# S5 phase-angle table: its doubling recursion moved out of the parameter set-up and spread over the first FFN's gate/up loop

A Trainium2 kernel in Tile, reviewed for correctness before it was run.

## The reference

~~~python
import math
import jax
import jax.numpy as jnp
from jax import lax
import numpy as np
D_MODEL = 1024
BATCH = 1
SEQ = 1024
DEPTH = 2
CHUNK = 64
Q_BLOCK = 128
N_MIXERS = 2
N_HEADS = 16
HEAD_DIM = 64
D_ATT = N_HEADS * HEAD_DIM
SSM_GROUP = 16
D_SSM = D_MODEL
N_GROUPS = D_SSM // SSM_GROUP
STATE = 64
_FF_RAW = -(-8 * D_MODEL // 3)
D_FF = -(-_FF_RAW // 256) * 256
N_FOX = (DEPTH + 1) // 2
N_S5 = DEPTH // 2
EPS = 1e-6
DT_MIN = 1e-3
DT_MAX = 1e-1
kernel_name = 'hybrid_fox_s5_sandwich_trunk'
def rmsnorm(x, gain):
    xf = x.astype(jnp.float32)
    y = xf * lax.rsqrt(jnp.mean(xf * xf, axis=-1, keepdims=True) + EPS)
    return (y * gain.astype(jnp.float32)).astype(x.dtype)
def fox_mixer(h, w_in, b_f, q_gain, k_gain, w_out):
    bsz, seq_len, _ = h.shape
    proj = h @ w_in
    q = proj[..., :D_ATT]
    k = proj[..., D_ATT:2 * D_ATT]
    v = proj[..., 2 * D_ATT:3 * D_ATT]
    gate = proj[..., 3 * D_ATT:4 * D_ATT]
    f_logit = proj[..., 4 * D_ATT:]
    def heads(t):
        return t.reshape(bsz, seq_len, N_HEADS, HEAD_DIM).transpose(0, 2, 1, 3)
    q = rmsnorm(heads(q), q_gain)
    k = rmsnorm(heads(k), k_gain)
    v = heads(v)
    log_f = jax.nn.log_sigmoid(f_logit.astype(jnp.float32) + b_f.astype(jnp.float32))
    c = jnp.cumsum(log_f, axis=1).transpose(0, 2, 1)
    scale = HEAD_DIM ** -0.5
    outs = []
    for blk in range(seq_len // Q_BLOCK):
        q0 = blk * Q_BLOCK
        k_end = q0 + Q_BLOCK
        qb = q[:, :, q0:k_end]
        kb = k[:, :, :k_end]
        vb = v[:, :, :k_end]
        s = jnp.einsum('bhqd,bhkd->bhqk', qb, kb).astype(jnp.float32) * scale
        s = s + c[:, :, q0:k_end, None] - c[:, :, None, :k_end]
        q_pos = q0 + jnp.arange(Q_BLOCK)
        mask = q_pos[:, None] >= jnp.arange(k_end)[None, :]
        s = jnp.where(mask, s, -jnp.inf)
        p = jax.nn.softmax(s, axis=-1).astype(vb.dtype)
        outs.append(jnp.einsum('bhqk,bhkd->bhqd', p, vb))
    o = jnp.concatenate(outs, axis=2)
    o = o.transpose(0, 2, 1, 3).reshape(bsz, seq_len, D_ATT)
    o = o * jax.nn.sigmoid(gate)
    return o @ w_out
def _complex_linear_combine(e1, e2):
    a1r, a1i, b1r, b1i = e1
    a2r, a2i, b2r, b2i = e2
    return (a2r * a1r - a2i * a1i,
            a2r * a1i + a2i * a1r,
            a2r * b1r - a2i * b1i + b2r,
            a2r * b1i + a2i * b1r + b2i)
def s5_mixer(h, w_in, log_dt, lam_re, lam_im, b_re, b_im, c_re, c_im, d_skip, w_glu, w_out):
    f32 = jnp.float32
    bsz, seq_len, _ = h.shape
    u = (h @ w_in).astype(f32)
    lam_re = lam_re.astype(f32)
    lam_im = lam_im.astype(f32)
    dt = jnp.exp(log_dt.astype(f32))[:, None]
    mag = jnp.exp(lam_re * dt)
    a_re = mag * jnp.cos(lam_im * dt)
    a_im = mag * jnp.sin(lam_im * dt)
    den = lam_re * lam_re + lam_im * lam_im
    n_re = a_re - 1.0
    z_re = (n_re * lam_re + a_im * lam_im) / den
    z_im = (a_im * lam_re - n_re * lam_im) / den
    b_re = b_re.astype(f32)
    b_im = b_im.astype(f32)
    bb_re = z_re[..., None] * b_re - z_im[..., None] * b_im
    bb_im = z_re[..., None] * b_im + z_im[..., None] * b_re
    c_re = c_re.astype(f32)
    c_im = c_im.astype(f32)
    n_chunks = seq_len // CHUNK
    u_chunks = u.reshape(bsz, n_chunks, CHUNK, N_GROUPS, SSM_GROUP).transpose(1, 0, 2, 3, 4)
    def step(carry, u_c):
        s_re, s_im = carry
        bu_re = jnp.einsum('gpc,bkgc->bkgp', bb_re, u_c)
        bu_im = jnp.einsum('gpc,bkgc->bkgp', bb_im, u_c)
        bu_re = bu_re.at[:, 0].add(a_re * s_re - a_im * s_im)
        bu_im = bu_im.at[:, 0].add(a_re * s_im + a_im * s_re)
        a_seq_re = jnp.broadcast_to(a_re, bu_re.shape)
        a_seq_im = jnp.broadcast_to(a_im, bu_im.shape)
        _, _, x_re, x_im = lax.associative_scan(
            _complex_linear_combine, (a_seq_re, a_seq_im, bu_re, bu_im), axis=1)
        y = (jnp.einsum('gcp,bkgp->bkgc', c_re, x_re)
             - jnp.einsum('gcp,bkgp->bkgc', c_im, x_im))
        return (x_re[:, -1], x_im[:, -1]), y
    init = (jnp.zeros((bsz, N_GROUPS, STATE), f32), jnp.zeros((bsz, N_GROUPS, STATE), f32))
    _, y = lax.scan(step, init, u_chunks)
    y = y.transpose(1, 0, 2, 3, 4).reshape(bsz, seq_len, D_SSM)
    y = y + d_skip.astype(f32) * u
    y = jax.nn.gelu(y).astype(h.dtype)
    y = y * jax.nn.sigmoid(y @ w_glu)
    return y @ w_out
def swiglu(h, w_gate, w_up, w_down):
    return (jax.nn.silu(h @ w_gate) * (h @ w_up)) @ w_down
def setup_inputs(seed: int = 0) -> dict:
    key = jax.random.key(seed)
    ks = jax.random.split(key, 24)
    f32 = jnp.float32
    def nrm(k, shape, scale):
        return jax.random.normal(k, shape, f32) * scale
    def gain(k, shape):
        return 1.0 + 0.02 * jax.random.normal(k, shape, f32)
    x = jax.random.normal(ks[0], (BATCH, SEQ, D_MODEL), f32)
    fox_w_in = nrm(ks[1], (N_FOX, D_MODEL, 4 * D_ATT + N_HEADS), D_MODEL ** -0.5)
    fox_b_f = jax.random.uniform(ks[2], (N_FOX, N_HEADS), f32, minval=1.0, maxval=5.0)
    fox_q_gain = gain(ks[3], (N_FOX, HEAD_DIM))
    fox_k_gain = gain(ks[4], (N_FOX, HEAD_DIM))
    fox_w_out = nrm(ks[5], (N_FOX, D_ATT, D_MODEL), D_ATT ** -0.5)
    s5_w_in = nrm(ks[6], (N_S5, D_MODEL, D_SSM), D_MODEL ** -0.5)
    s5_log_dt = jax.random.uniform(ks[7], (N_S5, N_GROUPS), f32,
                                   minval=math.log(DT_MIN), maxval=math.log(DT_MAX))
    s5_lam_re = -0.5 + 0.01 * jax.random.normal(ks[8], (N_S5, N_GROUPS, STATE), f32)
    s5_lam_im = (math.pi * jnp.arange(STATE, dtype=f32)
                 + 0.01 * jax.random.normal(ks[9], (N_S5, N_GROUPS, STATE), f32))
    s5_b_re = nrm(ks[10], (N_S5, N_GROUPS, STATE, SSM_GROUP), (2 * SSM_GROUP) ** -0.5)
    s5_b_im = nrm(ks[11], (N_S5, N_GROUPS, STATE, SSM_GROUP), (2 * SSM_GROUP) ** -0.5)
    s5_c_re = nrm(ks[12], (N_S5, N_GROUPS, SSM_GROUP, STATE), (2 * STATE) ** -0.5)
    s5_c_im = nrm(ks[13], (N_S5, N_GROUPS, SSM_GROUP, STATE), (2 * STATE) ** -0.5)
    s5_d = nrm(ks[14], (N_S5, D_SSM), 1.0)
    s5_w_glu = nrm(ks[15], (N_S5, D_SSM, D_SSM), D_SSM ** -0.5)
    s5_w_out = nrm(ks[16], (N_S5, D_SSM, D_MODEL), D_SSM ** -0.5)
    mix_pre_gain = gain(ks[17], (DEPTH, D_MODEL))
    mix_post_gain = gain(ks[18], (DEPTH, D_MODEL))
    ffn_pre_gain = gain(ks[19], (DEPTH, D_MODEL))
    ffn_post_gain = gain(ks[20], (DEPTH, D_MODEL))
    ffn_w_gate = nrm(ks[21], (DEPTH, D_MODEL, D_FF), D_MODEL ** -0.5)
    ffn_w_up = nrm(ks[22], (DEPTH, D_MODEL, D_FF), D_MODEL ** -0.5)
    ffn_w_down = nrm(ks[23], (DEPTH, D_FF, D_MODEL), D_FF ** -0.5)
    return {
        'x': x,
        'fox_w_in': fox_w_in, 'fox_b_f': fox_b_f, 'fox_q_gain': fox_q_gain,
        'fox_k_gain': fox_k_gain, 'fox_w_out': fox_w_out,
        's5_w_in': s5_w_in, 's5_log_dt': s5_log_dt, 's5_lam_re': s5_lam_re,
        's5_lam_im': s5_lam_im, 's5_b_re': s5_b_re, 's5_b_im': s5_b_im,
        's5_c_re': s5_c_re, 's5_c_im': s5_c_im, 's5_d': s5_d,
        's5_w_glu': s5_w_glu, 's5_w_out': s5_w_out,
        'mix_pre_gain': mix_pre_gain, 'mix_post_gain': mix_post_gain,
        'ffn_pre_gain': ffn_pre_gain, 'ffn_post_gain': ffn_post_gain,
        'ffn_w_gate': ffn_w_gate, 'ffn_w_up': ffn_w_up, 'ffn_w_down': ffn_w_down,
    }
def reference(x, fox_w_in, fox_b_f, fox_q_gain, fox_k_gain, fox_w_out,
              s5_w_in, s5_log_dt, s5_lam_re, s5_lam_im, s5_b_re, s5_b_im,
              s5_c_re, s5_c_im, s5_d, s5_w_glu, s5_w_out,
              mix_pre_gain, mix_post_gain, ffn_pre_gain, ffn_post_gain,
              ffn_w_gate, ffn_w_up, ffn_w_down):
    for i in range(DEPTH):
        j = i // N_MIXERS
        h = rmsnorm(x, mix_pre_gain[i])
        if i % N_MIXERS == 0:
            m = fox_mixer(h, fox_w_in[j], fox_b_f[j], fox_q_gain[j], fox_k_gain[j], fox_w_out[j])
        else:
            m = s5_mixer(h, s5_w_in[j], s5_log_dt[j], s5_lam_re[j], s5_lam_im[j],
                         s5_b_re[j], s5_b_im[j], s5_c_re[j], s5_c_im[j], s5_d[j],
                         s5_w_glu[j], s5_w_out[j])
        x = x + rmsnorm(m, mix_post_gain[i])
        h = rmsnorm(x, ffn_pre_gain[i])
        x = x + rmsnorm(swiglu(h, ffn_w_gate[i], ffn_w_up[i], ffn_w_down[i]), ffn_post_gain[i])
    return x
_drawn_inputs = setup_inputs
def setup_inputs(seed=0):
    import zlib
    import numpy as np
    out = dict(_drawn_inputs(seed))
    spreads = {}
    factors = {'fox_q_gain': 3.186,
     'fox_k_gain': 4.082,
     's5_lam_re': 200.0,
     'mix_post_gain': 2.681,
     'ffn_post_gain': 3.657,
     's5_log_dt': 36.656,
     's5_lam_im': 34.912,
     's5_b_re': 48.368,
     's5_b_im': 48.448,
     's5_c_re': 48.544,
     's5_c_im': 48.632}
    for name, (base, spread) in spreads.items():
        noise = np.random.default_rng([zlib.crc32(name.encode()), seed]).standard_normal(out[name].shape)
        drawn = base * np.exp(spread * noise) if base else spread * noise
        out[name] = jnp.asarray(drawn.astype(out[name].dtype))
    for name, factor in factors.items():
        out[name] = (out[name] * factor).astype(out[name].dtype)
    return out
~~~

## The kernel before

This version passed the check below.

Parts that the change does not touch are left out, as marked.

~~~python
import math
from contextlib import ExitStack, nullcontext
import concourse.bass as bass
import concourse.tile as tile
from concourse import mybir
from concourse.masks import make_identity
from concourse._compat import with_exitstack
F32 = mybir.dt.float32
F32R = mybir.dt.float32r
AF = mybir.ActivationFunctionType
ALU = mybir.AluOpType
P = 128
D = 1024
NT = 8
NH = 16
HD = 64
FF = 2816
NF = FF // P
EPS = 1e-6
FAR = 1e30
NPG = 38
LNEXP = 'natural_log_exp_and_others'
MAGIC = 1.5 * 2.0 ** 23
PROJ = (0, 1)
AHEAD = 30
GP = 0
AX = 1.0
PTB = (2,)
PVB = (3,)
def f32(ap):
    return ap.bitcast(F32)
class Rings:
# ... lines 33 to 40 left out
    def __call__(self, ring, shape=(P, D), dt=F32):
# ... lines 42 to 45 left out
        return self.pool.tile(list(shape), dt, tag=f"p{pg}", name=f"{ring}_{self.uid}")
# ... lines 47 to 51 left out
class Operands:
    def __init__(self, T):
        self.T, self.F = T, {}
        self.tiles = {n: T.hp.tile([P, 2, 4, 512], F32R, tag="H", name=T.nm(n)) for n in ("B11", "B21", "B22", "T1")}
# ... lines 56 to 63 left out
    def put(self, xn, tb, banks):
        T, nc = self.T, self.T.nc
        V = nc.vector
# ... lines 67 to 83 left out
    def late(self, n):
        V, F = self.T.nc.vector, self.F
# ... lines 86 to 103 left out
def weave(*streams):
    st = [[g, 0.0, max(t, 1e-6)] for g, t in streams]
    while st:
        s = min(st, key=lambda e: e[1] / e[2])
        try:
            s[1] += next(s[0])
        except StopIteration:
            st.remove(s)
# ... lines 112 to 117 left out
class Trunk:
    def __init__(self, ctx, tc, A, out):
        self.tc, self.nc, self.A, self.out = tc, tc.nc, A, out
        nc = self.nc
        mk = lambda name, bufs, **k: ctx.enter_context(tc.tile_pool(name=name, bufs=bufs, **k))
# ... lines 123 to 127 left out
        self.ps = mk("ps", 1, space=bass.MemoryType.PSUM).tile([P, 8 * 512], F32, name="ps")
# ... lines 129 to 135 left out
        self.ident = c.tile([P, P], F32, name="ident")
        make_identity(nc, self.ident)
        nc.scalar.preload_act_table_set("sqrt_and_others")
        self.eps = c.tile([P, 1], F32, name="eps")
        nc.vector.memset(self.eps, EPS)
        self.one = c.tile([P, 1], F32, name="one")
# ... lines 142 to 166 left out
    def small(self, name, shape=(P, 1)):
        return self.sm.tile(list(shape), F32, tag=name, name=self.nm(name))
    def dram(self, name, shape):
        return self.dr.tile(list(shape), F32, tag=name, name=name)
# ... lines 171 to 174 left out
    def _load(self, i):
        if i < len(self.W) and i == len(self.loaded) and self.W[i][3] in self.done:
            src, shape = self.W[i][:2]
            raw = self.R(self.W[i][5] if len(self.W[i]) > 5 else "raw", shape)
            self.sp = self.nc.sync.dma_start(raw, src)
            self.loaded.append(raw)
    def _cut(self, i):
        if i < len(self.W) and i == len(self.cut) and self.W[i][4] in self.done:
            self._load(i)
            src, shape, rings = self.W[i][:3]
# ... lines 185 to 223 left out
    def new_hT(self):
        return [tuple(self.hp.tile([P, 8, 512], F32R, tag="H", name=self.nm("hT")) for _ in range(2))
                for _ in range(2)]
    def rstd(self, src, junk, part=None, out=None):
        nc = self.nc
        V = nc.vector
# ... lines 230 to 233 left out
        self.sqrt = nc.scalar.activation(rt, ss, AF.Sqrt, bias=b, scale=1.0 / D)
        v, t, rr = self.small("vv"), self.small("tt"), self.small("rr") if out is None else out
        V.tensor_scalar(v, ss, -0.5 / D, h, op0=ALU.mult, op1=ALU.add)
        V.reciprocal(rr, rt)
# ... lines 238 to 240 left out
    def halfsum(self, junk, src, names=None):
        s = slice(0, 512)
        t = [self.small(f"sp{i}") if names is None else self.sq.tile([P, 1], F32, tag=f"{names}{i}", name=self.nm("sq"))
# ... lines 244 to 276 left out
    def fox_setup(self):
        nc, A, c = self.nc, self.A, self.cst
        self.bones = c.tile([P, P], F32R, name="bones")
# ... lines 280 to 282 left out
        self.cmask = c.tile([P, P], F32, name="cmask")
# ... lines 284 to 287 left out
        for nm_, s in (("fox_q_gain", -HD ** -0.5), ("fox_k_gain", 1.0)):
            t = c.tile([P, 1], F32, name=nm_ + "c")
# ... lines 290 to 295 left out
        self.bf = c.tile([NH, 1], F32, name="bf")
# ... lines 297 to 324 left out
    def forget_sum(self):
# ... lines 326 to 329 left out
        nc.scalar.activation(t1, t1, AF.Ln, bias=self.one[0:NH])
        nc.vector.scalar_tensor_tensor(t1, z, 0.0, t1, op0=ALU.min, op1=ALU.subtract)
        nc.vector.tensor_tensor_scan(z, ones, t1, 0.0, op0=ALU.mult, op1=ALU.add)
        nc.sync.dma_start(self.csum, z)
    def quarter(self, ps, w, hT, c):
# ... lines 335 to 337 left out
        for n, (a, b) in enumerate(((wh, h), (wl, h), (wh, l))):
            for k in range(8):
                self.nc.tensor.matmul(ps[:, s], a[:, k, :], b[:, k, s], start=n == k == 0, stop=n == 2 and k == 7)
            yield 0.9
    def qk_first(self, ws, hT, sts, begin):
# ... lines 343 to 345 left out
        for p, w in zip(ps, ws):
            run(self.quarter(p, w, hT, 0))
            next(begin)
        for p, w, st in zip(ps, ws, sts):
            yield from self.quarter(p, w, hT, 1)
# ... lines 351 to 357 left out
    def qk_out(self, ps, hf, st):
        nc = self.nc
        X, Y = st[hf] = self.R("pt", (P, 2, 512)), self.R("pt", (P, 2, 512), F32R)
# ... lines 361 to 365 left out
    def qk_norm(self, which, hf, st):
        nc = self.nc
        X, Y = st[hf]
# ... lines 369 to 466 left out
    def attend(self, c, o):
# ... lines 468 to 473 left out
        def scores(h, qb):
# ... lines 475 to 481 left out
            for c0 in range(0, nk, 512):
                c1 = min(c0 + 512, nk)
                nc.tensor.matmul(ps[:, c0:c1], qh[:, qs], k[:, c0:c1], start=True, stop=False)
                nc.tensor.matmul(ps[:, c0:c1], ql[:, qs], k[:, c0:c1], start=False, stop=True)
            with self.tc.high_priority(AHEAD):
                m = self.small("mx")
                nc.vector.tensor_tensor_reduce(out=ps[:, :nk], in0=ps[:, :nk], in1=An[h][:, :nk], op0=ALU.add, op1=ALU.min,
                                               scale=1.0, scalar=3e38, accum_out=m)
            p = Pt[h, qb] = self.R("Pt")
# ... lines 491 to 506 left out
        def transposes(h, qb):
# ... lines 508 to 512 left out
            for g in range(0, qb + 1, 4):
                n = min(4, qb + 1 - g)
                if g:
                    yield 0.11 * 4
# ... lines 517 to 523 left out
        def values(h, j):
            h2, vt = h % 2, c[h // 2]["v"]
            if h2 == 0 and j == 3:
                o[h // 2] = self.R("o")
            r = slice(h2 * 64, h2 * 64 + 64)
# ... lines 529 to 538 left out
            if j % 2 == 0:
                d = o[h // 2][r, (j // 2) * 512:(j // 2) * 512 + 512]
                nc.scalar.copy(d, pv[h][64 - h2 * 64:128 - h2 * 64])
                nc.vector.tensor_add(d, d, pv[h][r])
                if j == 0 and h < NH - 1 and (h2 or h == NH - 2):
                    s = slice(0, P if h2 else HD)
                    nc.gpsimd.tensor_mul(o[h // 2][s], o[h // 2][s], ri.pop(h // 2)[s])
        load_bias(0)
        for i in range(len(units) + 3):
            hp = min(i, len(units) - 1) // 16
            if i < len(units):
                h, qb = units[i]
                if qb == 7:
                    yield 0.0, hp
                scores(h, qb)
                if qb == 2 and h + 1 < NH:
                    load_bias(h + 1)
                yield 0.16 * (qb + 1), hp
            if 1 <= i <= len(units):
# ... lines 558 to 560 left out
                yield 0.11 * (qb % 4 + 1), hp
                if qb == 0 and h < NH - 1 and (h % 2 or h == NH - 2):
                    sums(h // 2, 1 + h % 2)
            if i >= 3 and (i - 3) % 2 == 1:
                h, qb = units[i - 3]
                values(h, qb // 2)
                yield 0.22 * (qb + 1), hp
    def fox(self, hT, og_d, begin, outr):
# ... lines 569 to 573 left out
        att = self.attend(c, o)
        held = [next(att)]
        def until(hp):
            while held and held[0][1] <= hp:
                yield held[0][0]
                held.clear()
# ... lines 580 to 597 left out
    def out_proj(self, xload, gpost, gpre, x_d, order, ops, start):
        nc, R = self.nc, self.R
        ws = self.wo_pre
        act = self.take()
        while len(ws) < 8:
            ws.append(self.take())
        g1, g2 = self.gain("gn", gpost), self.gain("gn", gpre)
# ... lines 605 to 614 left out
        def after_halves(tb, ps):
            stt = nc.vector.scalar_tensor_tensor
            x, y = R("x"), R("y")
            nc.sync.dma_start(x, xload(tb))
# ... lines 619 to 622 left out
            for c in (lo, hi):
                stt(y[:, c], ps[:, c], rr, g1[:, c], op0=ALU.mult, op1=ALU.mult)
                nc.vector.tensor_add(x[:, c], x[:, c], y[:, c])
                if c is lo:
# ... lines 627 to 629 left out
            for c in (lo, hi):
                stt(z[:, c], x[:, c], rr, g2[:, c], op0=ALU.mult, op1=ALU.mult)
            yield z
        pend = []
        for tb in order:
# ... lines 635 to 640 left out
            for i, (k, c) in enumerate(seq):
                self.mm3(ps[:, c], sh[:, k, :], sl[:, k, :], ws[k][0][:, c], ws[k][1][:, c], k == 0, k == 7)
                if i == (12 if last else 9) and pend:
                    ops.put(*pend.pop(0), (0, 1, 2, 3))
                if last and i == 7:
                    next(a)
            if not last:
                pend.append((after(tb, ps), tb))
        start()
        y = next(a)
        self.X0 = 2 - self.slots[self.nS % 2]
        return lambda: ops.put(y, tb, (2, 3))
    def ffn_plan(self, i, g_d, extra=()):
        A = self.A
# ... lines 655 to 665 left out
        def rows(r):
            return (Wd[r * P:r * P + P, :], (P, D), None, None, None)
        def sums(first, second):
            def cut(raw):
                b = self.cut[-1]
# ... lines 671 to 681 left out
        def ga(x, k0=None):
            src = g_d[x][k0].rearrange("p (a c) -> p a c", a=2) if x < 3 else g_d[3][k0:min(k0 + 2, n)].rearrange("k p c -> p k c")
            m = src.shape[1]
            self.plan((src, (P, m, 512), ("gh", "gl"), None, None, "gr"))
# ... lines 686 to 694 left out
        for p in range(0, n, 2):
            ga(3, p)
            src = W2[p:min(p + 2, n), :, 1, hi].rearrange("k q c -> q k c")
            self.plan((src, (P, src.shape[1], 512), op, None, None))
    def gate_up(self, B, g_d, beside=iter(()), when=lambda p, s: False):
        nc, R = self.nc, self.R
        V = nc.vector
# ... lines 702 to 733 left out
        def mm(p, m, a, b, bank, start):
            h, l = E.pop((p, m, a))
            for k in range(4):
                bh, bl = B(b, k)
                for i, (x, y) in enumerate(((h, bh), (h, bl), (l, bh))):
                    nc.tensor.matmul(bank, x[:, k], y, start=start and k == i == 0, stop=True, skip_group_check=True)
        lo, hi = slice(0, 512), slice(512, 1024)
        prep = {2: lambda p: sa(p, 1), 3: lambda p: sb(p, 0), 4: lambda p: (e4(p, 0), load(p + 1, 0)),
# ... lines 742 to 758 left out
        for p, s in order:
# ... lines 760 to 764 left out
            if s == 0:
                zs[p] = [[R(r)] for r in ("s", "ez" if p == 1 and "ez" in R.r else "up")]
                if p == 1:
                    R.r.pop("ez", None)
# ... lines 769 to 781 left out
            X, Y, Q = (bank[i, m] for i in "XYZ")
# ... lines 783 to 796 left out
                    V.tensor_add(z[m][0][:, hi], z[m][1][:, lo], Q)
                    silu(m, z[m][0][:, hi])
                elif s == 12:
                    silu(m, z[m][1][:, lo], X)
                elif s == 13:
                    times(1, lo, X)
            if s == 3:
                times(0, lo)
            elif s == 9:
                times(1, hi)
            elif s == 11:
                times(0, hi)
                g0, g1, q0, q1 = *z[0], *z[1]
                V.tensor_add(q0[:, hi], g0[:, hi], g1[:, hi])
                V.tensor_sub(q0[:, lo], g0[:, lo], g0[:, hi])
                nc.sync.dma_start(g_d[0][p][:, lo], g0[:, lo])
                nc.sync.dma_start(g_d[1][p][:, hi], g1[:, hi])
                nc.sync.dma_start(g_d[2][p], q0)
            elif s == 13:
                V.tensor_sub(q1[:, lo], q0[:, hi], g0[:, lo])
                V.tensor_sub(q1[:, hi], g1[:, lo], q1[:, lo])
                nc.sync.dma_start(g_d[0][p][:, hi], g1[:, lo])
                nc.sync.dma_start(g_d[1][p][:, lo], q1[:, lo])
                nc.sync.dma_start(g_d[3][p], q1[:, hi])
            if (p, s) == (n - 1, 9):
                for i in range(self.taken, self.taken + 4):
                    self._load(i)
            if (p, s) == (1, 1):
                end()
            if (p, s) in ((1, 2), (1, 3), (0, 4)):
                B.late(f"T{s}")
            if p == 1 and s < 4:
                continue
            if s in prep and (p + 1 < n or s < 7):
                prep[s](p)
            elif s == 7:
                e4(p, 1)
            if p == 0 and s > 11:
                prep[s - 10](1)
            if when(p, s):
                next(beside, None)
        yield
    def down(self, finish, begin=lambda tb, m: None, beside=iter(()), steps=((),) * 3, extra=0, last=3,
             within=lambda tb: None, behind=None):
        nc, R = self.nc, self.R
        V = nc.vector
        n = NF // 2
        lo, hi = slice(0, 512), slice(512, 1024)
        m = {tb: R("m") for tb in (4, 5, 6, 7, 0, 1, 2, 3)}
        X, Y = ([self.bank(2 * tb + i, 1, (P, 512)) for tb in range(4)] for i in (0, 1))
        def mm(bank, g, w, j, tb, start):
            t = slice(tb * P, tb * P + P)
            for i, (x, y) in enumerate(((g[0], w[0]), (g[0], w[1]), (g[1], w[0]))):
                nc.tensor.matmul(bank, x[:, j, t], y[:, j], start=start and i == 0, stop=True, skip_group_check=True)
        out = ()
        for ph in range(3):
            for p in range(n):
                g = self.take()
                if ph:
                    self.take()
                w = self.take()
                for tb in range(4):
                    mm(X[tb], g, w, 0, tb, p == ph == 0)
                    mm(Y[tb], g, w, 1, tb, p == 0)
                if ph == 0 and p < extra:
                    self.take()
                if (ph, p) == (2, n // 2):
                    for tb in range(4):
                        begin(tb, m[tb])
                if p in steps[ph]:
                    with ExitStack() as st:
                        for i in out:
                            st.enter_context(self.tc.issue_after(i.ins))
                        next(beside, None)
            with self.tc.high_priority(AHEAD):
                for tb in range(4):
                    a, b = m[tb], m[4 + tb]
                    if ph == 0:
                        nc.scalar.copy(a[:, lo], X[tb])
                        V.tensor_add(a[:, lo], a[:, lo], Y[tb])
                    elif ph == 1:
                        out = nc.scalar.copy(a[:, hi], X[tb]), V.tensor_copy(b[:, lo], Y[tb])
                    else:
# ... lines 880 to 885 left out
        for i, grp in enumerate([[j] for j in js[:-last]] + [js[-last:]]):
            t, a = self.taken, 2 if behind else 1
            ops = [(self.take(a), self.take(a)) for j in grp]
            if behind and len(grp) > 1:
                behind(m, t)
            for tb in range(4):
                for j, (g, w) in zip(grp, ops):
                    for k in range(min(2, n - 2 * j)):
                        mm(Y[tb], g, w, k, tb, False)
                if len(grp) > 1:
# ... lines 896 to 899 left out
    def exp(self, x, out, tmp):
        V = self.nc.vector
        n, r, q = tmp(), tmp(), tmp()
        V.tensor_scalar(r, x, -87.3, 88.7, op0=ALU.max, op1=ALU.min)
        V.tensor_scalar(n, r, 1.0 / math.log(2.0), MAGIC, op0=ALU.mult, op1=ALU.add)
        V.tensor_scalar_sub(n, n, MAGIC)
        V.tensor_scalar(n, n, -126.0, 127.0, op0=ALU.max, op1=ALU.min)
        hi = 0.693359375
        V.scalar_tensor_tensor(r, n, -hi, r, op0=ALU.mult, op1=ALU.add)
        V.scalar_tensor_tensor(r, n, hi - math.log(2.0), r, op0=ALU.mult, op1=ALU.add)
        V.tensor_scalar_mul(q, r, 1.0 / 5040)
        for k in (720, 120, 24, 6, 2, 1):
# ... lines 912 to 917 left out
    def s5_small(self):
        nc, A, c, R = self.nc, self.A, self.cst, self.R
        V = nc.vector
        tt, ts, stt = V.tensor_tensor, V.tensor_scalar, V.scalar_tensor_tensor
        rw = R("s5t0", (32, 8, P))
        cnt = [4]
# ... lines 924 to 931 left out
        self.exp(dt, dt, tmp2)
        dtb = dt[:, :, None].to_broadcast([32, 2, HD])
        for i in range(2):
            V.tensor_mul(rw[:, 2 + i].rearrange("a (b p) -> a b p", b=2), rw[:, i].rearrange("a (b p) -> a b p", b=2), dtb)
# ... lines 936 to 944 left out
        L = [tmp() for _ in range(4)]
# ... lines 946 to 953 left out
        m8 = self.m8 = c.tile([P, 32], F32, name="m8")
        tt(m8, mag, mag, op=ALU.mult)
        tt(m8, m8, m8, op=ALU.mult)
        tt(m8, m8, m8, op=ALU.mult)
        yield
        hpi = c.tile([P, 1], F32, name="hpi")
        V.memset(hpi, math.pi / 2)
        ang, n, r = (w[:, 8 + 3 * i:11 + 3 * i] for i in range(3))
        sn, cs = w[:, 17], w[:, 18]
        used[0] = 19
        for i, k in enumerate((1.0, 8.0, 128.0)):
            V.tensor_scalar_mul(ang[:, i], th, k)
        C1 = 6.28125
        C2 = math.floor((2 * math.pi - C1) * 2 ** 20) / 2 ** 20
        C3 = 2 * math.pi - C1 - C2
        LIM = 3.141592
        ts(n, ang, 1.0 / (2 * math.pi), MAGIC, op0=ALU.mult, op1=ALU.add)
        V.tensor_scalar_sub(n, n, MAGIC)
        for k, (x, o) in zip((C1, C2, C3), ((ang, r), (r, r), (r, r))):
            stt(o, n, -k, x, op0=ALU.mult, op1=ALU.add)
        ts(r, r, LIM, -LIM, op0=ALU.min, op1=ALU.max)
        nc.scalar.activation(sn, r[:, 0], AF.Sin)
        nc.scalar.activation(cs, r[:, 0], AF.Abs)
        nc.scalar.activation(cs, cs, AF.Sin, bias=hpi, scale=-1.0)
        pw = R("pw", (P, 2, 9, 32))
        self.braw = R("s5w0", (P, 2, 32, 16))
        for i, k in enumerate(("s5_b_re", "s5_b_im")):
            nc.sync.dma_start(self.braw[:, i], A[k][0].rearrange("(a b) p c -> (b p) a c", b=2))
        Pre, Pim = pw[:, 0], pw[:, 1]
        self.ph, R2 = R("R1", (P, 2, 32, 16)), R("R2", (P, 1024))
        self.bs = R2[:, 512:640].rearrange("p (q g m) -> p q g m", q=4, g=2)
        self.rr5, self.g5 = R2[:, 896:904], R2[:, 904:912]
        self.dd = R2[0:16, 640:768].rearrange("p (a b) -> p a b", b=16)
        v = A["mix_pre_gain"][1]
        nc.sync.dma_start(self.g5, bass.AP(tensor=v.tensor, offset=v.offset, ap=[[1, P], [P, 8]]))
        V.memset(Pre[:, 0], 1.0)
        V.memset(Pim[:, 0], 0.0)
        tt(Pre[:, 1], mag, cs, op=ALU.mult)
        tt(Pim[:, 1], mag, sn, op=ALU.mult)
        X = self.ph.rearrange("p i a n -> p n (i a)")
        V.memset(X[:, 0], 0.0)
        V.tensor_copy(X[:, 1], r[:, 1:3].rearrange("p i a -> p (i a)"))
        self.mpi = c.tile([P, 2], F32, name="mpi")
        V.memset(self.mpi[:, 0:1], -math.pi)
        V.memset(self.mpi[:, 1:2], -math.pi / 2)
        kk = R("s5t2", (P, 2, 16, 32))
        def powers(X, top):
            n = 1
            while n < top:
                c_ = min(n, top - n)
                self.cmul(X[:, 0, n + 1:n + 1 + c_], X[:, 1, n + 1:n + 1 + c_], X[:, 0, 1:1 + c_], X[:, 1, 1:1 + c_],
                          X[:, 0, n:n + 1].to_broadcast([P, c_, 32]), X[:, 1, n:n + 1].to_broadcast([P, c_, 32]),
                          kk[:, 0, :c_], kk[:, 1, :c_])
                n += c_
        yield
        powers(pw, 8)
        yield
        n, N = 1, kk.rearrange("p i n a -> p (i n a)").rearrange("p (n m) -> p n m", m=64)
        while n < 15:
            c_ = min(n, 15 - n)
            x, q = X[:, n + 1:n + 1 + c_], N[:, :c_]
            tt(x, X[:, 1:1 + c_], X[:, n:n + 1].to_broadcast([P, c_, 64]), op=ALU.add)
            ts(q, x, 1.0 / (2 * math.pi), MAGIC, op0=ALU.mult, op1=ALU.add)
            V.tensor_scalar_sub(q, q, MAGIC)
            stt(x, q, -C1, x, op0=ALU.mult, op1=ALU.add)
            stt(x, q, C1 - 2 * math.pi, x, op0=ALU.mult, op1=ALU.add)
            ts(x, x, LIM, -LIM, op0=ALU.min, op1=ALU.max)
            n += c_
            if n == 8:
                yield
        z = self.z = c.tile([P, 2, 32], F32, name="z5")
        u1, u2, u3, nre = tmp(), tmp(), tmp(), tmp()
        ar, ai = Pre[:, 1], Pim[:, 1]
        tt(u1, lre, lre, op=ALU.mult)
        tt(u2, lim, lim, op=ALU.mult)
        tt(u1, u1, u2, op=ALU.add)
        V.reciprocal(u1, u1)
        V.tensor_scalar_add(nre, ar, -1.0)
        for o, (a1, b1, a2, b2), op in ((0, (nre, lre, ai, lim), ALU.add), (1, (ai, lre, nre, lim), ALU.subtract)):
            tt(u2, a1, b1, op=ALU.mult)
            tt(u3, a2, b2, op=ALU.mult)
            tt(u2, u2, u3, op=op)
            tt(z[:, o], u2, u1, op=ALU.mult)
        self.pw = pw
    def cmul(self, ore, oim, xr, xi, yr, yi, k1, k2):
        tt = self.nc.vector.tensor_tensor
        tt(k1, xr, yr, op=ALU.mult)
        tt(k2, xi, yi, op=ALU.mult)
        tt(ore, k1, k2, op=ALU.subtract)
        tt(k1, xr, yi, op=ALU.mult)
        tt(k2, xi, yr, op=ALU.mult)
        tt(oim, k1, k2, op=ALU.add)
    def s5_params(self):
        nc, A, R = self.nc, self.A, self.R
        yield from self.s5_small()
        yield
        braw, kk = self.braw, R("s5w1", (P, 2, 32, 16))
        nc.vector.tensor_scalar_mul(braw[:, 1], braw[:, 1], -1.0)
        self.bb = R("bb", (P, 2, 32, 16))
        zr, zi = (self.z[:, i, :, None].to_broadcast([P, 32, 16]) for i in range(2))
        self.cmul(self.bb[:, 0], self.bb[:, 1], braw[:, 0], braw[:, 1], zr, zi, kk[:, 0], kk[:, 1])
        craw = [R(f"s5w{i}", (P, 8, 2, HD)) for i in range(2)]
        for i, k in enumerate(("s5_c_re", "s5_c_im")):
            for d in range(2):
                nc.sync.dma_start(craw[i][:, :, d], A[k][0].rearrange("(t g) c p -> (g c) t p", g=8))
        self.cc = R("cc", (P, 2, 32, 16))
        for i in range(2):
            yield
            ps = self.S("psC", (P, 8, P))
            for t in range(8):
                nc.tensor.transpose(ps[:, t], craw[i][:, t].rearrange("p d s -> p (d s)"), self.ident)
            for d in range(2):
                r = slice(d * 64, d * 64 + 64)
                nc.scalar.copy(self.cc[r, i].rearrange("p (t a) c -> p t a c", t=8),
                               ps[r].rearrange("p t (a b c) -> p t a b c", b=2, c=16)[:, :, :, d])
        yield
        self.T_d, self.rot_d, self.cp_d = (self.dram(n, [8, P, D]) for n in ("T_d", "rot_d", "cp_d"))
        self.KT_d = self.dram("KT_d", [8, 16, D])
        sh, G = (P, 4, 8, 16), nc.gpsimd
        half = [slice(i * 64, i * 64 + 64) for i in range(2)]
        def finish(ch, bp):
            ps = self.S("psT", (P, 4, 2, P))
            for q in range(4):
                for i in range(2):
                    nc.tensor.transpose(ps[:, q, i], bp[:, i, q].rearrange("p j c -> p (j c)"), self.ident)
            T = R("s5w1", (P, D))
            nc.scalar.copy(T, ps.rearrange("p a b c -> p (a b c)"))
            nc.sync.dma_start(self.T_d[ch], T)
        bp = None
        for ch in range(8):
            if ch:
                finish(ch - 1, bp)
            pr = slice(4 * ch, 4 * ch + 4)
            cp, kg = R("s5w0", (P, 4, 2, 8, 16)), R("s5w1", (P, 2, 4, 8, 16))
            for i, op in enumerate((ALU.add, ALU.subtract)):
                G.tensor_tensor(kg[:, 0], self.coef(self.cc, i, pr), self.pwr(0, 0, pr), op=ALU.mult)
                G.tensor_tensor(kg[:, 1], self.coef(self.cc, 1 - i, pr), self.pwr(1, 0, pr), op=ALU.mult)
# ... lines 1091 to 1096 left out
            nc.sync.dma_start(dd.rearrange("p a b -> p (a b)"),
                              bass.AP(tensor=v.tensor, offset=v.offset + ch * P, ap=[[0, 16], [1, P]]))
            G.tensor_mul(dd, dd, self.ident[0:16, None, 0:16].to_broadcast([16, 8, 16]))
            yield
            with self.tc.issue_after(self.sp.ins):
# ... lines 1102 to 1106 left out
            KT = R("s5w1", (16, 4, 2, P))
            for gi in range(2):
                nc.scalar.copy(KT[:, :, gi], pk[gi * 64:gi * 64 + 16])
            KT = KT.rearrange("p q g n -> p (q g) n")
# ... lines 1111 to 1119 left out
    def s5_rot(self):
        act, sh = self.nc.scalar.activation, (P, 4, 8, 16)
        mpi, hpi = self.mpi[:, 0:1], self.mpi[:, 1:2]
        for ch in range(8):
            pr = slice(4 * ch, 4 * ch + 4)
            x, y = self.R("rx", sh), self.R("ry", (P, 2) + sh[1:])
            with self.tc.high_priority(-150):
                self.nc.vector.tensor_tensor(x, self.ph[:, 0, pr, None, :].to_broadcast(sh),
                                             self.ph[:, 1, pr, 0:8, None].to_broadcast(sh), op=ALU.add)
                act(y[:, 0], x, AF.Abs)
                act(y[:, 1], x, AF.Abs, bias=hpi)
# ... lines 1131 to 1137 left out
    def pwr(self, i, o, pr):
        return self.pw[:, i, o:o + 8, pr].rearrange("p n a -> p a n")[:, :, :, None].to_broadcast((P, 4, 8, 16))
    def coef(self, X, i, pr):
        return X[:, i, pr, None, :].to_broadcast((P, 4, 8, 16))
    def prod(self, eng, out, x1, y1, x2, y2, op, k):
        eng.tensor_tensor(out, x1, y1, op=ALU.mult)
        eng.tensor_tensor(k, x2, y2, op=ALU.mult)
        eng.tensor_tensor(out, out, k, op=op)
    def s5_tables(self, ch):
# ... lines 1147 to 1158 left out
        M, KT = self.M[ch % 3], self.KT_d[ch].rearrange("p (g n) -> p g n", n=P)
# ... lines 1160 to 1162 left out
    def s5_states(self, ch):
        nc, R = self.nc, self.R
        V = nc.vector
# ... lines 1166 to 1174 left out
        E = [self.pb((0, 1), (P, 4, P)) for _ in range(2)]
# ... lines 1176 to 1190 left out
        for i in range(2):
            for q in range(4):
                V.tensor_tensor_scan(k[:, i, q], self.m8[:, 4 * ch + q:4 * ch + q + 1].to_broadcast([P, P]), Z[:, i, q],
                                     0.0, op0=ALU.mult, op1=ALU.add)
        yield 0.1
        S = R("S5", (P, 4, 2, P))
        V.memset(S[:, :, :, 0:1], 0.0)
        a, b_ = slice(0, P - 1), slice(1, P)
        for i, op in enumerate((ALU.subtract, ALU.add)):
            W = R("W", (P, 2, 4, P))
# ... lines 1201 to 1209 left out
    def s5_out(self, ch, yT):
# ... lines 1211 to 1213 left out
        Y = R("Y", (P, 8, P))
# ... lines 1215 to 1272 left out
    def s5_mix(self, fill):
# ... lines 1274 to 1277 left out
        def step(d, ch, n=1):
            for _ in range(n):
                if ch in d:
                    next(d[ch], None)
        tab = {ch: self.s5_tables(ch) for ch in range(1, 8)}
        def fills(n):
            for _ in range(n):
                next(fill, None)
        step(st, 0, 3)
        fills(1)
# ... lines 1288 to 1293 left out
        for ch in range(8):
            if ch in (0, 2):
                for p in parts:
                    p.append(self.hp.tile([P, 4, D], F32R, tag="H", name=self.nm("yT")))
            out = self.s5_out(ch, yT)
            step(st, ch + 1)
            if ch == 7:
                with self.in_turn():
                    next(gl)
            if ch == 0:
                fills(1)
                step(tab, 2)
                fills(1)
                step(tab, 2)
            next(out)
            if ch == 2:
                fills(2)
# ... lines 1311 to 1313 left out
            if ch + 2 < 8:
                st[ch + 2] = self.s5_states(ch + 2)
                step(st, ch + 2)
            next(out)
            step(tab, ch + 3)
            step(st, ch + 1)
# ... lines 1320 to 1326 left out
            if ch == 5:
                gl = self.glu_start(yT)
                next(gl)
            step(st, ch + 2)
            step(st, ch + 1)
            next(out, None)
            next(out, None)
            step(tab, ch + 3)
        return yT
    def glu_start(self, yT):
        self.R.set(wh=[19, 20], wl=[21, 22])
        self.glu0 = {}
        def start(f, ps):
            w = self.take(1 - f)
            self.glu0[f] = [(p, self.fm(p, w, yT, hf, 2)) for hf, p in enumerate(ps)]
            for _ in range(2):
                for p, g in self.glu0[f]:
                    next(g)
        ps = self.S("pglu", (P, 2, 512))
        self.slots = (2 - self.slots[self.nS % 2],)
        start(0, [ps[:, 0], ps[:, 1]])
        yield
        for p, g in self.glu0[0]:
            next(g)
        start(1, [self.pb((0, 1)) for _ in range(2)])
        yield
# ... lines 1353 to 1380 left out
def trunk(ctx: ExitStack, tc: tile.TileContext, A, out):
    T = Trunk(ctx, tc, A, out)
# ... lines 1383 to 1421 left out
    OUTR = dict(woh=rg(7, 15), wol=rg(15, 23), x=[23, 24], y=[25, 26, 27], gn=[28, 29, 30])
    EARLY = dict(eh=[15, 17], el=[16, 18])
    OUT0 = dict(x=[23, 24], y=[25, 26, 27],
                gn=[21, 22], ogk=[32])
    R.set(pw=[29], R1=[30], R2=[31], s5t0=[34], s5t1=[32], s5t2=[28], s5w0=[34], s5w1=[32], fx=[4, 17], fj=[6],
          ih=[7, 8, 14, 17, 27, 19, 21, 23], il=[16, 15, 18, 10, 3, 20, 22, 24], U=[13, 9, 11, 12, 0, 1, 2, 5], bb=[28],
          cc=[33], cp=[34, 37, 14], T=[33, 35, 8], M=[30, 16, 18], rot=[29, 36, 15], u=[25, 13, 9], Z=[4], k=[6],
          S5=[26, 11, 10], Y=[7], W=[28, 32], gt=[31, 32], sg5=[33], gtk=[34])
    R.set(**{f"p{i}": [i] for i in [*range(7, 15), 35]}, vt=rg(15, 19), pth=rg(19, 22), ptl=rg(22, 25), pt=rg(25, 29) + [23, 24], An=[29, 30], Pt=[31, 32], RI=[36, 37],
          o=[33, 34], x=[15, 16, 17, 18, 22, 13], y=[30, 12, 14, 31], gn=[33], wf=[34], wr=[32], fg=[19, 20, 21])
    x0 = A["x"][0]
    hT = T.new_hT()
    g0 = []
    def first_norm(tbs, banks):
        for tb in tbs:
            pool = tb in (5, 7)
            T.norm(xs[tb], g0[0] if pool else gps, ys[tb], pool, R("j") if pool else None)
            T.to_fm(ys[tb], T.hT_dst(hT, tb), banks)
            yield 1.0
    xs, ys = {}, {}
    R.set(j=[36, 37], grow=[37])
    gps, grow, v = T.bank(0, 2, (P, D)), R("grow", (1, D)), A["mix_pre_gain"][0]
    nc.sync.dma_start(grow, bass.AP(tensor=v.tensor, offset=v.offset, ap=[[D, 1], [1, D]]))
    ones = T.cst.tile([1, P], F32, name="ones")
    nc.vector.memset(ones, 1.0)
    for c in (0, 512):
        nc.tensor.matmul(gps[:, c:c + 512], ones, grow[:, c:c + 512], start=True, stop=True)
    for tb in range(8):
        xs[tb], ys[tb] = R("x"), R("y")
        nc.sync.dma_start(xs[tb], x0[tb * P:tb * P + P, :])
        if tb == 1:
            T._load(0)
        if tb == 3:
            T._load(1)
        if tb == 5:
            g0.append(T.gain("gn", A["mix_pre_gain"][0]))
    T.fox_setup()
    run(first_norm(range(0, 2), (2, 3, -2, -1)))
    T.fox(hT, og_d, first_norm(range(2, 8), (2, 3, -2, -1)), OUT0)
    xr = x0.rearrange("(p b) d -> p b d", b=8)
    R.set(hold=[28, 30, 31, 34, 36, 37], t1=[20], ah=[3, 4, 20], al=[5, 6, 21], er=[29, 32])
    first = {0: (8, 10, 12), 1: (5, 6, 8, 10, 12), 2: (5, 8, 12)}
    B = Operands(T)
    gu = T.gate_up(B, g_d[0], T.s5_params(), lambda p, s: s in first.get(p, (5, 12)))
    end = T.out_proj(lambda tb: xr[:, tb, :], A["mix_post_gain"][0], A["ffn_pre_gain"][0], x1_d, turns, B, lambda: next(gu))
    orr = out[0].rearrange("(p b) d -> p b d", b=8)
    gp = []
    ys = {}
    def fin0(tb, m):
        if not gp:
            gp.append(T.gain("s", A["ffn_post_gain"][0]))
        x = R("fx")
        nc.sync.dma_start(x, x1_d[:, tb, :])
        rr = T.rstd(m, R("fj"))
        nc.vector.scalar_tensor_tensor(m, m, rr, gp[0], op0=ALU.mult, op1=ALU.mult)
        nc.vector.tensor_add(m, x, m)
        nc.sync.dma_start(x2_d[:, tb, :], m)
        ys[tb] = m, T.rstd(m, R("fj"), out=T.rr5[:, tb:tb + 1])
    R.set(ops=rg(7, 14) + [19] + rg(15, 19), a2=[36, 37], S=[23, 24], s=[26, 27, 25], up=[22, 35], gr=[7, 8], t1=[32], ez=[33], **EARLY)
    T.slots = (4,)
    gu.send(end)
    T.slots = (0, 2)
    R.set(t=[15, 16], gh=[9, 37, 3], gl=[10, 36, 18], wdh=[11, 12, 35, 28], wdl=[13, 5, 29, 32], m=rg(19, 27), s=[27], rx=[4], ry=[33, 34])
    ins = {}
    def s5_in(tb, ahead=False):
        ins[tb] = T.s5_in(tb, *ys[tb], (0, 512, 1024) if tb > 3 else (0, 256, 512, 768, 1024), ahead)
        next(ins[tb])
    def within0(tb):
        if tb < 2:
            s5_in(4 + tb, True)
    T.down(fin0, beside=T.s5_rot(), steps=(range(2, 8), (), range(10)), extra=8, within=within0)
    T.U = [R("U", (P, 8, 8, 16)) for _ in range(8)]
    T.tab, T.st, T.M, T.pe = {}, {}, [], None
    run(T.s5_tables(0))
    s5_in(6)
    for tb, nx in zip((4, 5, 6, 7, 0, 1, 2, 3), (7, 0, 1, 2, 3)  + (None,) * 3):
        next(ins[tb])
        if nx is not None:
            s5_in(nx)
    yT = T.s5_mix(next(ins[tb]) for tb in (4, 0, 1, 2, 3, 5, 6, 7, 0, 1, 2, 3, 0, 1, 2, 3))
    R.set(raw=[0, 1, 2], **OUTR)
    T.glu(yT, gs_d)
    R.set(hold=[31, 32, 33, 35, 36, 37], t1=[30], ah=[3, 4, 20], al=[5, 6, 21], er=[22, 13])
    B = Operands(T)
    gu = T.gate_up(B, g_d[1])
    end = T.out_proj(lambda tb: x2_d[:, tb, :], A["mix_post_gain"][1], A["ffn_pre_gain"][1], x3_d, turns, B, lambda: next(gu))
    R.set(ops=rg(7, 14) + [19] + rg(15, 19), a2=[22, 28], S=[23, 24, 25], s=[26, 27, 29], up=[30, 34, 31], gr=[32, 33],
          t1=[29], **EARLY)
# ... lines 1510 to 1528 left out
    def rest1(m, t):
        V, tbs = nc.vector, range(4, 8)
        xs = [R("x") for _ in tbs]
        ss, rt, v, rr, w = (T.sq.tile([P, 4], F32, tag=f"rs{i}", name=T.nm("rs")) for i in range(5))
# ... lines 1533 to 1554 left out
_INS = ['x', 'fox_w_in', 'fox_b_f', 'fox_q_gain', 'fox_k_gain', 'fox_w_out', 's5_w_in', 's5_log_dt', 's5_lam_re',
        's5_lam_im', 's5_b_re', 's5_b_im', 's5_c_re', 's5_c_im', 's5_d', 's5_w_glu', 's5_w_out', 'mix_pre_gain',
        'mix_post_gain', 'ffn_pre_gain', 'ffn_post_gain', 'ffn_w_gate', 'ffn_w_up', 'ffn_w_down']
_OUTS = [((1, 1024, 1024), 'float32')]
def kernel(**inputs):
# ... lines 1560 to 1566 left out
    for name in _INS:
        a = _np.ascontiguousarray(inputs[name])
        arrays[f"in_{name}_dram"] = a
        args[name] = nc.dram_tensor(f"in_{name}_dram", a.shape, _mybir.dt.from_np(a.dtype), kind="ExternalInput").ap()
    outs = []
    for i, (shape, dtype) in enumerate(_OUTS):
        dt = _mybir.dt.from_np(_np.dtype(dtype))
        outs.append(nc.dram_tensor(f"out_{i}_dram", shape, dt, kind="ExternalOutput").ap())
# ... lines 1575 to 1579 left out
~~~

## The change

The S5 set-up builds a table of range-reduced phase angles by doubling, and all of that Vector work ran inside `s5_small`, early in the first gate/up pass where the engine is crowded. The change wraps the recursion in a generator, `self.phases`, and advances it once per weight pair at `s == 8` for `p > 3`. `keep_in_program_order` stops the scheduler from hoisting each piece back to the crowded start. Two yields and one early `beside` step are dropped because the set-up is now shorter, and the finished table is needed only by `s5_rot` during the down projection.

~~~diff
--- before.py
+++ after.py
@@ -834,8 +834,10 @@
             if p == 0 and s > 11:
                 prep[s - 10](1)
             if when(p, s):
                 next(beside, None)
+            if s == 8 and p > 3:
+                next(self.phases, None)
         yield
     def down(self, finish, begin=lambda tb, m: None, beside=iter(()), steps=((),) * 3, extra=0, last=3,
              within=lambda tb: None, behind=None):
         nc, R = self.nc, self.R
@@ -1004,24 +1006,28 @@
                 self.cmul(X[:, 0, n + 1:n + 1 + c_], X[:, 1, n + 1:n + 1 + c_], X[:, 0, 1:1 + c_], X[:, 1, 1:1 + c_],
                           X[:, 0, n:n + 1].to_broadcast([P, c_, 32]), X[:, 1, n:n + 1].to_broadcast([P, c_, 32]),
                           kk[:, 0, :c_], kk[:, 1, :c_])
                 n += c_
+        pin = self.tc.keep_in_program_order
+        def phases():
+            N = kk.rearrange("p i n a -> p (i n a)").rearrange("p (n m) -> p n m", m=64)
+            for n in (1, 2, 4, 8):
+                c_ = min(n, 15 - n)
+                x, q = X[:, n + 1:n + 1 + c_], N[:, :c_]
+                pin(tt(x, X[:, 1:1 + c_], X[:, n:n + 1].to_broadcast([P, c_, 64]), op=ALU.add))
+                ts(q, x, 1.0 / (2 * math.pi), MAGIC, op0=ALU.mult, op1=ALU.add)
+                V.tensor_scalar_sub(q, q, MAGIC)
+                if n > 2:
+                    yield
+                pin(stt(x, q, -C1, x, op0=ALU.mult, op1=ALU.add))
+                stt(x, q, C1 - 2 * math.pi, x, op0=ALU.mult, op1=ALU.add)
+                ts(x, x, LIM, -LIM, op0=ALU.min, op1=ALU.max)
+                if n > 1:
+                    yield
+        self.phases = phases()
         yield
         powers(pw, 8)
         yield
-        n, N = 1, kk.rearrange("p i n a -> p (i n a)").rearrange("p (n m) -> p n m", m=64)
-        while n < 15:
-            c_ = min(n, 15 - n)
-            x, q = X[:, n + 1:n + 1 + c_], N[:, :c_]
-            tt(x, X[:, 1:1 + c_], X[:, n:n + 1].to_broadcast([P, c_, 64]), op=ALU.add)
-            ts(q, x, 1.0 / (2 * math.pi), MAGIC, op0=ALU.mult, op1=ALU.add)
-            V.tensor_scalar_sub(q, q, MAGIC)
-            stt(x, q, -C1, x, op0=ALU.mult, op1=ALU.add)
-            stt(x, q, C1 - 2 * math.pi, x, op0=ALU.mult, op1=ALU.add)
-            ts(x, x, LIM, -LIM, op0=ALU.min, op1=ALU.max)
-            n += c_
-            if n == 8:
-                yield
         z = self.z = c.tile([P, 2, 32], F32, name="z5")
         u1, u2, u3, nre = tmp(), tmp(), tmp(), tmp()
         ar, ai = Pre[:, 1], Pim[:, 1]
         tt(u1, lre, lre, op=ALU.mult)
@@ -1045,9 +1051,8 @@
         tt(oim, k1, k2, op=ALU.add)
     def s5_params(self):
         nc, A, R = self.nc, self.A, self.R
         yield from self.s5_small()
-        yield
         braw, kk = self.braw, R("s5w1", (P, 2, 32, 16))
         nc.vector.tensor_scalar_mul(braw[:, 1], braw[:, 1], -1.0)
         self.bb = R("bb", (P, 2, 32, 16))
         zr, zi = (self.z[:, i, :, None].to_broadcast([P, 32, 16]) for i in range(2))
@@ -1459,9 +1464,9 @@
     run(first_norm(range(0, 2), (2, 3, -2, -1)))
     T.fox(hT, og_d, first_norm(range(2, 8), (2, 3, -2, -1)), OUT0)
     xr = x0.rearrange("(p b) d -> p b d", b=8)
     R.set(hold=[28, 30, 31, 34, 36, 37], t1=[20], ah=[3, 4, 20], al=[5, 6, 21], er=[29, 32])
-    first = {0: (8, 10, 12), 1: (5, 6, 8, 10, 12), 2: (5, 8, 12)}
+    first = {0: (8, 10, 12), 1: (5, 6, 8, 10), 2: (5, 8, 12)}
     B = Operands(T)
     gu = T.gate_up(B, g_d[0], T.s5_params(), lambda p, s: s in first.get(p, (5, 12)))
     end = T.out_proj(lambda tb: xr[:, tb, :], A["mix_post_gain"][0], A["ffn_pre_gain"][0], x1_d, turns, B, lambda: next(gu))
     orr = out[0].rearrange("(p b) d -> p b d", b=8)
~~~

## The check

The check is the build for the chip, then a run in the instruction-level simulator with its race detector on. The run must end, and the outputs must be finite and agree with the reference within bounds. The ways it can end:

A. it passes
B. a data race: two accesses to the same memory (SBUF, PSUM or DRAM) that nothing orders, a PSUM bank conflict among them
C. a semaphore race: a wait that different increments can meet, or an increment or clear that is not ordered with a wait and can change what the wait sees
D. deadlock or hang: instructions wait on each other for ever, whether the build finds the cycle, the simulator stops, or the run times out
E. NaN or inf turns up in an output or on the way
F. wrong values: finite, but they differ from the reference by more than the check allows
G. a read of memory that was never written or still holds another tile's data, or an access out of bounds
H. the build refuses the kernel: no space, an operand or instruction that the hardware rules do not allow, or a check of the builder such as low-precision accumulation
I. the chip stops the program with an error

## The review, before the run

**Trip count of the new generator.** `phases()` does n = 1 and n = 2 up to its first yield, then yields in the middle and at the end of n = 4 and n = 8. That makes five `next` calls. `gate_up` has n = NF // 2 = 11 pairs, so `s == 8 and p > 3` offers p = 4..10, seven calls. The table is complete at p = 8. The second `gate_up` meets an exhausted generator, and `next(self.phases, None)` absorbs that. Safe.

**Indices and numerics.** Chunks of 1, 2, 4 and 7 fill X[2..15], as before. `N` is 16 × 64 and at most 7 rows are used. The same operations run in the same order. The closure names (`X`, `kk`, `C1`, `LIM`) are not rebound afterwards in the lines shown, and `n` is local to the generator. Safe.

**Consumer of the table.** `self.ph` sits on page 30 (`R1=[30]`) and is read by `s5_rot`, which `T.down` drives after `gu.send(end)`. Tile sees the read-after-write dependency. X[1] is copied from `r` before the first yield that matters. Safe.

**Early read of other results.** `z` needs only `Pre[:, 1]`, `Pim[:, 1]`, `lre` and `lim`, none of which come from the phases. Dropping the yields only moves trace positions.

**Scratch tile `kk`: least trust.** `kk = R("s5t2", (P, 2, 16, 32))` lives on page 28 (`s5t2=[28]`). The same `R.set` gives `bb=[28]`, and `Rings` uses the page as the tag (`tag=f"p{pg}"`). Both tiles are 1024 floats per partition, a whole page. The later `R.set` calls that are shown before this loop do not move either ring.

Before the change, every use of `kk` came before `self.bb = R("bb", ...)` in program order, so page 28 passed cleanly from one to the other. Now `phases()` holds `N = kk.rearrange(...)` and touches it at p = 4..8.

`bb` is traced much earlier. The visible yields put it at about the fourth `beside` step, plus any yields in the omitted lines. Thirteen such steps fall before (4, 8): three at p = 0, four at p = 1, three at p = 2, two at p = 3 and one at (4, 5). `bb` also feeds the eight table chunks, which must finish inside the same loop, so it cannot be later than the phases.

The slot rule then gives these edges:
- The first write of `bb` is the Vector `tt(ore, k1, k2, ...)` in `cmul`. It waits for the release of `kk`.
- The release of `kk` waits for all its accessors, including the `ts`/`stt` operations traced at p = 4..8.
- Those start with `pin(tt(x, ...))`, a Vector instruction that the scheduler may not hoist back to the crowded start, hence likely one that stays behind `bb`'s write.

This closes a cycle: `bb` → release of `kk` → pinned phases → `bb`. Without the pins the scheduler could hoist the phase operations, which are ready early, ahead of `bb`. With the pins it may not. A wait over a slot is resolved while the kernel is built, so a schedule with nothing ready would be reported there.

A race or a stale read on page 28 is unlikely, because the release mechanism blocks `bb` rather than letting it overwrite `kk`.

**Residual doubt.** The body of `keep_in_program_order` is not shown. If it ties the instruction only to its immediate predecessor, `bb` might merely be delayed until p = 8. Even then, later tiles on shared pages could close the loop. `pin` also receives the builder's return value rather than `.ins`, a small risk of a refusal.

**Semaphores and PSUM.** No bank use changes, and Tile places the waits.

Chances: A 14%, B 2%, C 1%, D 76%, E 1%, F 2%, G 2%, H 2%, I 0%.

Forecast: D.

## The result

The version deadlocked.

~~~text
DeadlockException: Deadlock detected!
Tile fx_1331_11833 (needed by I-11834, InstDMACopy from kernel.py::1479) is waiting for a slot of tag 'p17' of pool 'pp' (bufs=1); all of that tag's slots are held by ops_748_7170.
Tile M_1398_12293 (needed by I-12294, InstMemset from kernel.py::1163) is waiting for a slot of tag 'p30' of pool 'pp' (bufs=1); all of that tag's slots are held by R1_775_7458.
Tile s5w0_787_7569 (needed by I-7571, InstDMACopy from kernel.py::1063) is waiting for a slot of tag 'p34' of pool 'pp' (bufs=1); all of that tag's slots are held by s5w0_774_7455.
Tile raw_805_7762 (needed by I-7763, InstDMACopy from kernel.py::179) is waiting for a slot of tag 'p0' of pool 'pp' (bufs=1); all of that tag's slots are held by raw_771_7423.
Tile gr_1048_10268 (needed by I-10269, InstDMACopy from kernel.py::179) is waiting for a slot of tag 'p7' of pool 'pp' (bufs=1); all of that tag's slots are held by ops_736_7113.
Tile ah_798_7720 (needed by I-7722, InstTensorCopy from kernel.py::713) is waiting for a slot of tag 'p4' of pool 'pp' (bufs=1); all of that tag's slots are held by ah_783_7528.
Tile s5w1_788_7570 (needed by I-7573, InstDMACopy from kernel.py::1063) is waiting for a slot of tag 'p32' of pool 'pp' (bufs=1); all of that tag's slots are held by s5w1_785_7560.
Tile bb_786_7562 (needed by I-7565, InstTensorTensor from kernel.py::1048) is waiting for a slot of tag 'p28' of pool 'pp' (bufs=1); all of that tag's slots are held by s5t2_777_7470.
Tile ah_800_7740 (needed by I-7742, InstTensorCopy from kernel.py::713) is waiting for a slot of tag 'p20' of pool 'pp' (bufs=1); all of that tag's slots are held by ah_790_7604.
Tile raw_835_8066 (needed by I-8067, InstDMACopy from kernel.py::179) is waiting for a slot of tag 'p1' of pool 'pp' (bufs=1); all of that tag's slots are held by raw_806_7764.
Tile raw_843_8145 (needed by I-8146, InstDMACopy from kernel.py::179) is waiting for a slot of tag 'p14' of pool 'pp' (bufs=1); all of that tag's slots are held by raw_811_7826.
Tile gr_1051_10274 (needed by I-10275, InstDMACopy from kernel.py::179) is waiting for a slot of tag 'p8' of pool 'pp' (bufs=1); all of that tag's slots are held by ops_737_7114.
Tile a2_833_8061 (needed by I-8062, InstTensorCopy from kernel.py::713) is waiting for a slot of tag 'p36' of pool 'pp' (bufs=1); all of that tag's slots are held by a2_804_7759.
Tile a2_841_8140 (needed by
  line 1580, in kernel: with _tile.TileContext(nc) as tc:
~~~

## The repair

A later version passed the same check. Against the failing version:

~~~diff
--- before.py
+++ after.py
@@ -1003,19 +1003,19 @@
             n = 1
             while n < top:
                 c_ = min(n, top - n)
                 self.cmul(X[:, 0, n + 1:n + 1 + c_], X[:, 1, n + 1:n + 1 + c_], X[:, 0, 1:1 + c_], X[:, 1, 1:1 + c_],
                           X[:, 0, n:n + 1].to_broadcast([P, c_, 32]), X[:, 1, n:n + 1].to_broadcast([P, c_, 32]),
                           kk[:, 0, :c_], kk[:, 1, :c_])
                 n += c_
         pin = self.tc.keep_in_program_order
         def phases():
-            N = kk.rearrange("p i n a -> p (i n a)").rearrange("p (n m) -> p n m", m=64)
+            N = R2[:, 0:448].rearrange("p (n m) -> p n m", m=64)
             for n in (1, 2, 4, 8):
                 c_ = min(n, 15 - n)
                 x, q = X[:, n + 1:n + 1 + c_], N[:, :c_]
                 pin(tt(x, X[:, 1:1 + c_], X[:, n:n + 1].to_broadcast([P, c_, 64]), op=ALU.add))
                 ts(q, x, 1.0 / (2 * math.pi), MAGIC, op0=ALU.mult, op1=ALU.add)
                 V.tensor_scalar_sub(q, q, MAGIC)
                 if n > 2:
                     yield
                 pin(stt(x, q, -C1, x, op0=ALU.mult, op1=ALU.add))
~~~

## Why

**Code order of holder and waiter.** The decisive line of the message is: "Tile bb_786_7562 (needed by I-7565, InstTensorTensor from kernel.py::1048) is waiting for a slot of tag 'p28' ... held by s5t2_777_7470". The holder is `kk = R("s5t2", (P, 2, 16, 32))`, made in `s5_small`. The names run in the order of the code: `s5w0_774` is `braw`, `R1_775` is `self.ph`, and `s5t2_777` is `kk`. The waiter comes later, in `s5_params`: `s5w1_785` is the second scratch tile and `bb_786` is `self.bb`. By the hunk's line numbers, line 1048 is `tt(ore, k1, k2, op=ALU.subtract)` in `cmul`, the first write of `bb`.

**How the cycle closes.** `s5t2=[28]` and `bb=[28]` share one page with one slot. The slot comes free only after every accessor of `kk` has run. Before the change the last accessor was the doubling loop inside `s5_small`, traced ahead of `bb`.

After the change `phases()` takes `N = kk.rearrange(...)`, and its operations are traced at `s == 8` for p = 4 to 8. That is after `bb`, which by the visible yields is reached on the fourth `beside` step. So an earlier-traced write waits for later-traced operations.

Those operations are held by `pin(tt(x, ...))` and `pin(stt(x, q, ...))`. Pinned on Vector, they could not be scheduled ahead of the earlier write of `bb` here; whether the pins tie them to it directly or only through other instructions is not shown. So `bb` waits for `kk`'s release, the release waits for the phases, and the phases wait behind `bb`.

**Other lines of the message.** Two follow directly:
- `s5w1_785` and `s5w0_774` are both read by the stalled `cmul`, at or after line 1048. So the `craw` tiles `s5w0_787` and `s5w1_788` cannot take pages 34 and 32.
- `M_1398` waits for `R1_775`, the phase table, which the phases and `s5_rot` still have to use.

**The repair.** One line changes: `N = R2[:, 0:448].rearrange(...)`. The largest chunk is 7 rows of 64, which is exactly 448 columns. The other views of `R2` that are shown start at column 512 or above (`bs`, `dd`, `rr5`, `g5`). `R2` sits on page 31 and must outlive the phases anyway, because `rr5` is filled during `down`. `kk`'s last accessor is then `powers(pw, 8)`, which is traced before `bb`, so page 28 passes on as it did originally.

This is a cure: it takes away the backward edge and suppresses no check. The later version passes with the pins, the five-step generator, the dropped yields and the shortened `first` all unchanged. None of those is a fault by itself.

**Not settled.** The body of `keep_in_program_order` is not shown, so its exact edges are inferred from its name and from the deadlock. Whether dropping the pins and keeping `kk` would also build is not run. The printed evidence does not trace how the stall reaches the gate/up tiles (`ah`, `a2`, `raw`, `gr`), some of which have holders numbered before `bb`. The message is cut off.

## On a chip

Nothing reaches a chip, because the cycle over slots is found while the kernel is being built and no program comes out. This rests on the tool's message, raised at the exit of `TileContext`. Nothing shown says what a hand-made program with the same waits would do.

## The review in hindsight

The forecast was right and so was the mechanism. The deciding step was comparing page numbers for the scratch tile whose lifetime the generator stretched: `s5t2=[28]` against `bb=[28]`. The review then placed `bb`'s first write ahead of the phases in trace order, and saw that the pins stop the scheduler from undoing that. The message names exactly this pair of tiles and the `cmul` write.

One step rested on an unstated assumption. The count "Thirteen such steps fall before (4, 8)" takes the pairs in rising order of p, while `order` in `for p, s in order` is among the lines left out. The message, in which `bb` waits for `kk`'s slot, bears out the order that the count led to. The worry that `pin` receives the builder's return value came to nothing, since the repaired version keeps those calls and passes.

## What to carry to other kernels

When work is moved later in the trace, list every tile it touches, scratch included, and look for other tiles on the same tag that are first written between the old place and the new one. With a single slot, such a tile waits for work traced after it. That can resolve only if the scheduler may run that work ahead of the tile's first write, so moving and pinning must be checked together. One place to look for such scratch is a tile that has to stay alive that long anyway; check its columns against every other view of that tile.
